# A change to a kernel

A Trainium2 kernel in raw Bass. Each change is traced through the code before it is run; then its result is given, and at the end why.

## The inputs

From the reference program:

~~~python
D_MODEL = 1024
BATCH = 1
SEQ = 256
DEPTH = 1
SC_WIDTH = D_MODEL
CONV_K = 3
GMLP_WIDTH = D_MODEL
GMLP_GROUPS = 8
GMLP_GROUP_DIM = GMLP_WIDTH // GMLP_GROUPS
CHUNK = 128
N_EXPERTS = 32
TOP_K = 4
D_FF = D_MODEL
SWIGLU_LIMIT = 7.0
SWIGLU_ALPHA = 1.702
MOE_BLOCK = 256
NORM_EPS = 1e-6
D_IN = 3 * SC_WIDTH + 2 * GMLP_WIDTH + 2 * D_MODEL
kernel_name = "hybrid_conv_gmlp_moe_adaln_trunk"
_drawn_inputs = setup_inputs
def setup_inputs(seed: int = 0) -> dict:
    key = jax.random.key(seed)
    ks = jax.random.split(key, 19)
    def nrm(k, shape, std):
        return jax.random.normal(k, shape, jnp.float32) * std
    return {
        "x": nrm(ks[0], (BATCH, SEQ, D_MODEL), 1.0),
        "c": nrm(ks[1], (BATCH, D_MODEL), 1.0),
        "w_ada": nrm(ks[2], (DEPTH, D_MODEL, 6 * D_MODEL), 0.5 * D_MODEL ** -0.5),
        "b_ada": nrm(ks[3], (DEPTH, 6 * D_MODEL), 0.1),
        "norm_mix_g": 1.0 + nrm(ks[4], (DEPTH, D_MODEL), 0.05),
        "w_in": nrm(ks[5], (DEPTH, D_MODEL, D_IN), D_MODEL ** -0.5),
        "conv_w": nrm(ks[6], (DEPTH, CONV_K, SC_WIDTH), CONV_K ** -0.5),
        "w_spatial": nrm(ks[7], (DEPTH, GMLP_GROUPS, CHUNK, CHUNK), CHUNK ** -0.5),
        "b_spatial": 1.0 + nrm(ks[8], (DEPTH, GMLP_GROUPS, CHUNK), 0.1),
        "ln_v_g": 1.0 + nrm(ks[9], (DEPTH, GMLP_WIDTH), 0.05),
        "w_out": nrm(ks[10], (DEPTH, D_MODEL, D_MODEL), D_MODEL ** -0.5),
        "norm_ffn_g": 1.0 + nrm(ks[11], (DEPTH, D_MODEL), 0.05),
        "router_w": nrm(ks[12], (DEPTH, D_MODEL, N_EXPERTS), D_MODEL ** -0.5),
        "router_b": nrm(ks[13], (DEPTH, N_EXPERTS), 0.01),
        "w_gate_up": nrm(ks[14], (DEPTH, N_EXPERTS, D_MODEL, 2 * D_FF), D_MODEL ** -0.5),
        "b_gate_up": nrm(ks[15], (DEPTH, N_EXPERTS, 2 * D_FF), 0.02),
        "w_down": nrm(ks[16], (DEPTH, N_EXPERTS, D_FF, D_MODEL), D_FF ** -0.5),
        "b_down": nrm(ks[17], (DEPTH, N_EXPERTS, D_MODEL), 0.02),
        "final_norm_g": 1.0 + nrm(ks[18], (D_MODEL,), 0.05),
    }
def setup_inputs(seed=0):
    import zlib
    import numpy as np
    out = dict(_drawn_inputs(seed))
    spreads = {}
    factors = {'b_spatial': 3.601, 'ln_v_g': 6.097, 'router_b': 11.754, 'b_gate_up': 8.0, 'b_down': 8.0}
    for name, (base, spread) in spreads.items():
        noise = np.random.default_rng([zlib.crc32(name.encode()), seed]).standard_normal(out[name].shape)
        drawn = base * np.exp(spread * noise) if base else spread * noise
        out[name] = __import__('jax').numpy.asarray(drawn.astype(out[name].dtype))
    for name, factor in factors.items():
        out[name] = (out[name] * factor).astype(out[name].dtype)
    return out
~~~

## The kernel

This version passes the check below. Parts that the changes do not touch are left out, as marked.

~~~python
import concourse.bass as bass
from concourse import mybir
from contextlib import ExitStack
def hybrid_trunk(nc, x_in, c_in, w_ada, b_ada, norm_mix_g, w_in, conv_w, w_spatial, b_spatial, ln_v_g,
                 w_out, norm_ffn_g, router_w, router_b, w_gate_up, b_gate_up, w_down, b_down,
                 final_norm_g, out):
    f32, i32, u32 = mybir.dt.float32, mybir.dt.int32, mybir.dt.uint32
    ALU, ACT, AX = mybir.AluOpType, mybir.ActivationFunctionType, mybir.AxisListType
    ds = bass.ds
    P = 128
    DEPTH, D, D_IN = w_in.shape
    T = x_in.shape[1]
    E = router_w.shape[2]
    FF = w_down.shape[2]
    NG = w_spatial.shape[1]
    TOP_K = 4
    LIMIT, ALPHA, EPS = 7.0, 1.702, 1e-6
    TA = T // P
# ... lines 19 to 26 stand in the diff
    SECTIONS = [SC_C, SC_X, SC_B, GATE_A, U_, GATE_B]
    NS = len(SECTIONS)
    UW = KT * HALF
    RING = 8
# ... lines 31 to 39 left out
    with ctx:
        def sb(name, shape, dt=f32):
            return ctx.enter_context(nc.sbuf_tensor(name, shape, dt))
        def sem(name):
            return ctx.enter_context(nc.semaphore(name))
        W = sb("W", [P, SLOTS * UW])
        x_sb = sb("x_sb", [P, TA, D])
        HV = sb("HV", [P, TA, D])
        hT = sb("hT", [P, KT, T])
        mT = sb("mT", [P, KT, T])
        mod = sb("mod", [P, 3, HALF])
        EW = sb("EW", [P, 3 * HALF])
        b_gu = sb("b_gu", [P, HALF])
        ident = sb("ident", [P, P])
        iota = sb("iota", [P, CAP])
        pos = sb("pos", [P, TA, E])
        wts = sb("wts", [P, TA, E])
        cols = sb("cols", [P, 5 * KT])
        stat = sb("stat", [P, 64])
        rounds = sb("rounds", [1, E], i32)
# ... lines 60 to 65 left out
        ws_nat = tmp[:, 0:D].rearrange("p (g s) -> p g s", g=NG)
        bs_all = tmp[:, 3 * D:4 * D].rearrange("p (g t) -> p g t", g=NG)
        wsT = tmp[:, 4 * D:5 * D].rearrange("p (g t) -> p g t", g=NG)
        lng = tmp[:, 5 * D:6 * D]
# ... lines 70 to 76 stand in the diff
        rb = late[:, 7 * P + E:7 * P + 2 * E]
        cT = late[:, 7 * P + 2 * E:7 * P + 2 * E + KT]
# ... lines 79 to 83 left out
        rows = EW[0:5 * KT, HALF:HALF + P]
# ... lines 85 to 92 left out
        topi = mod[:, 0, 12 * E + 16:12 * E + 32].bitcast(u32).rearrange("p (a j) -> p a j", a=TA)
        topf = mod[:, 0, 12 * E + 32:12 * E + 48].rearrange("p (a j) -> p a j", a=TA)
# ... lines 95 to 119 stand in the diff
        s_x = sem("s_x"); s_rows = sem("s_rows"); s_bada = sem("s_bada"); s_gffn = sem("s_gffn")
        s_ws = sem("s_ws"); s_bs = sem("s_bs"); s_lng = sem("s_lng"); s_rw = sem("s_rw")
        s_bgu = sem("s_bgu"); s_bdn = sem("s_bdn"); s_gfin = sem("s_gfin"); s_out = sem("s_out")
# ... lines 123 to 129 stand in the diff
        xnT_done = sem("xnT_done"); rowsT_done = sem("rowsT_done"); cols_ready = sem("cols_ready")
# ... lines 131 to 133 left out
        wsT_done = sem("wsT_done"); wsT_ready = sem("wsT_ready")
# ... lines 135 to 140 left out
        mix_done = sem("mix_done"); gm_done = sem("gm_done"); gm_sb = sem("gm_sb")
        x2_ready = sem("x2_ready"); x2_sq = sem("x2_sq"); x2_var = sem("x2_var"); x2_std = sem("x2_std")
        fs_row = sem("fs_row"); fs_done = sem("fs_done"); fh_done = sem("fh_done")
        h2_ready = sem("h2_ready"); h2T_done = sem("h2T_done"); h2T_act = sem("h2T_act"); h2T_dve = sem("h2T_dve")
# ... lines 145 to 151 stand in the diff
        s_down = [sem(f"s_down{q}") for q in range(4)]
        s_ready = sem("s_ready"); sw_ready = sem("sw_ready"); sel_ready = sem("sel_ready")
        gathered = sem("gathered"); hg_ready = sem("hg_ready"); hTg_done = sem("hTg_done")
        hTg_ready = sem("hTg_ready"); gate_done = sem("gate_done"); gmin_ready = sem("gmin_ready")
        sig_ready = sem("sig_ready"); gs_ready = sem("gs_ready"); swT_done = sem("swT_done")
# ... lines 157 to 168 stand in the diff
        in_v = w_in[0].rearrange("(k p) n -> p k n", p=P)
# ... lines 170 to 181 left out
            return act_order.index((h, s, b)) + 1
# ... lines 183 to 188 stand in the diff
                if kind == "ada":
                    src = ada_v[h, :, :, 4 * HALF * s:4 * HALF * (s + 1)]
                    dst = slot(n % RING).rearrange("p (k n) -> p k n", k=2)
                else:
                    c0 = (s * D if kind == "in" else 0) + h * HALF
                    src = (in_v if kind == "in" else out_v)[:, :, c0:c0 + HALF]
                    dst = slot(n % RING).rearrange("p (k n) -> p k n", k=KT)
# ... lines 196 to 203 left out
            def load_down(e, qs):
                for q in qs:
                    sp.dma_start(w_half(DOWN_SLOT, slice(2 * q, 2 * q + 2)),
                                 dn_v[e, q, :, :, :]).then_inc(s_down[q], 16)
            sp.wait_ge(unit_used, NU - RING + 4)
            load_gate_up(0, 0)
            sp.wait_ge(m_ready, NH * NH)
            load_down(0, (0, 1, 2))
# ... lines 212 to 218 stand in the diff
            with sp.Fori(1, E // 2) as i:
                for r in range(2):
                    e = 2 * i + r
                    sp.wait_ge(passed, e - 1)
                    load_gate_up(e, r)
                    sp.wait_ge(passed, e)
# ... lines 225 to 232 left out
        def _(pool):
            done = [0]
            def one(ins, signal):
                ins.then_inc(pool_step, 1)
                done[0] += 1
                pool.wait_ge(pool_step, done[0])
                if signal is not None:
                    pool.nop().then_inc(signal, 1)
            G_ = nc.gpsimd
            one(G_.memset(ident[:, :], 0.0), None)
            one(G_.affine_select(out=ident[:, :], in_=ident[:, :], compare_op=ALU.not_equal, fill=1.0,
                                 base=0, pattern=[[-1, P]], channel_multiplier=1), c_ident)
# ... lines 245 to 247 left out
            one(G_.affine_select(out=ws_nat, in_=ws_nat, compare_op=ALU.is_ge, fill=0.0,
                                 base=0, pattern=[[0, NG], [-1, P]], channel_multiplier=1), ws_masked)
            one(G_.memset(below, 1.0), None)
# ... lines 251 to 277 stand in the diff
            gf = norm_ffn_g[0].rearrange("(j n) -> j n", j=NH)
            for j in range(NH):
                act.dma_start(gffn[32 * j:32 * j + 32, :], gf[j].partition_broadcast(32)).then_inc(s_gffn, 16)
            act.dma_start(rw, router_w[0].rearrange("(k p) e -> p k e", p=P)).then_inc(s_rw, 16)
            act.dma_start(rb, router_b[0].partition_broadcast(P)).then_inc(s_rw, 16)
            act.dma_start(b_gu[:, :], b_gate_up[0].rearrange("e (j n) -> (e j) n", j=4)).then_inc(s_bgu, 16)
            act.wait_ge(s_x, 16)
# ... lines 285 to 345 left out
            for b in (2, 3):
                A(hT[:, 2 * b:2 * b + 2, :], B[b][:, :].rearrange("p (k t) -> p k t", t=T), ACT.Copy).then_inc(h2T_act, 1)
            act.wait_ge(top_ready, 1)
            for a in range(TA):
                A(topw[:, a, :], top[:, a, 0:TOP_K], ACT.Exp, bias=negm[:, a:a + 1],
                  accum_out=esum[:, a:a + 1]).then_inc(exp_done, 1)
# ... lines 352 to 401 stand in the diff
                    act.wait_ge(x3_var, a + 1)
                    A(stat[:, STD3 + a:STD3 + a + 1], stat[:, VAR3 + a:VAR3 + a + 1], ACT.Sqrt).then_inc(x3_std, 1)
        @block.vector
        def _(dve):
            V = nc.vector
            steps = [0]
            def step(ins):
                steps[0] += 1
                ins.then_inc(dve_step, 1)
                dve.wait_ge(dve_step, steps[0])
            dve.wait_ge(x_sq, TA)
            V.tensor_scalar(stat[:, VAR:VAR + TA], stat[:, SS:SS + TA], 1.0 / D, EPS, ALU.mult, ALU.add).then_inc(x_var, 1)
            dve.wait_ge(x_std, 1)
            step(V.reciprocal(stat[:, RST:RST + TA], stat[:, STD:STD + TA]))
            for a in range(TA):
                V.tensor_scalar(HV[:, a, :], x_sb[:, a, :], stat[:, RST + a:RST + a + 1], None, ALU.mult).then_inc(xn_ready, 1)
            dve.wait_ge(rowsT_done, 1)
# ... lines 419 to 427 stand in the diff
                dve.wait_ge(ada_done, i + 1)
                V.tensor_tensor(mod[:, i, :], B[7][:, :], mod[:, i, :], ALU.add).then_inc(mod_ready, 1)
# ... lines 430 to 434 left out
            V.scalar_tensor_tensor(scm.rearrange("p (j q) -> p j q", j=NH), mt[:, 2:4, :, 0], 1.0,
                                   cols[:, 0:KT].rearrange("p (j q) -> p j q", j=NH), ALU.add, ALU.mult).then_inc(scale_ready, 1)
            dve.wait_ge(scale_ready, 1)
            dve.wait_ge(xnT_done, 1)
# ... lines 439 to 444 stand in the diff
            dve.wait_ge(v_sq, TA)
            V.tensor_scalar(stat[:, VVAR:VVAR + TA], stat[:, VSS:VSS + TA], 1.0 / D, EPS, ALU.mult, ALU.add).then_inc(v_var, 1)
# ... lines 447 to 549 left out
            for a in range(TA):
                V.tensor_reduce(wts[:, a, :], oh[:, a].rearrange("p j e -> p e j"), AX.X, ALU.add).then_inc(wts_ready, 1)
            dve.wait_ge(rank_done, 1)
# ... lines 553 to 642 stand in the diff
            expert(E - 2, 0)
            expert(E - 1, 1, last=True)
            for n in range(TA * NH):
                a, h = n // NH, n % NH
                cs = slice(h * HALF, (h + 1) * HALF)
                dve.wait_ge(y_all, 1)
# ... lines 649 to 652 left out
            for a in range(TA):
# ... lines 654 to 660 left out
                for h in range(NH):
                    cs = slice(h * HALF, (h + 1) * HALF)
                    V.scalar_tensor_tensor(x_sb[:, a, cs], x_sb[:, a, cs], stat[:, RST3 + a:RST3 + a + 1],
                                           slot(GATE_SLOT[0])[:, cs], ALU.mult, ALU.mult).then_inc(o_ready, 1)
        @block.tensor
        def _(pe):
            M = nc.tensor.matmul
            TR = nc.tensor.transpose
            def arrived(n):
                pe.wait_ge(s_slot[n % RING], 16 * (n // RING + 1))
# ... lines 671 to 680 stand in the diff
                    c = T * (k % 2) + P * a
                    t = TR(B[k // 2][:, c:c + P], HV[:, a, k * P:(k + 1) * P], ident[:, :])
            t.then_inc(xnT_done, 1)
            def modulation(i):
# ... lines 685 to 700 left out
                pe.nop().then_inc(ada_done, 1)
            modulation(0)
            pe.wait_ge(mod_ready, 1)
            for q in range(QW):
                t = TR(B[7][:, P * q:P * q + P], mod[:, 0, P * q:P * q + P], ident[:, :])
# ... lines 706 to 712 stand in the diff
# ... lines 713 to 715 left out
                for a in range(TA):
                    for k in range(KT):
                        t = M(B[4 + 2 * h + a][:, :], hT[:, k, a * P:(a + 1) * P], w[:, k, :], start=(k == 0), stop=(k == KT - 1))
# ... lines 719 to 724 stand in the diff
# ... lines 725 to 732 left out
            for h in range(NH):
                for i, s in enumerate(SECTIONS):
                    n = unit_no[("in", s, h)]
                    arrived(n)
# ... lines 737 to 742 stand in the diff
# ... lines 743 to 756 left out
# ... lines 757 to 769 stand in the diff
# ... lines 770 to 776 left out
                pe.nop().then_inc(unit_used, 1)
# ... lines 778 to 789 stand in the diff
                for a in range(TA):
                    c = T * (k % 2) + P * a
# ... lines 792 to 809 left out
            M(B[6][:, E:2 * E], ones, mask[:, 0, :], start=False, stop=True)
            M(B[6][:, 2 * E:3 * E], ones, mask[:, 0, :], start=True, stop=False)
# ... lines 812 to 828 stand in the diff
            t.then_inc(wT_done, 1)
            pe.wait_ge(wT_ready, 1)
# ... lines 831 to 835 left out
            pe.wait_ge(hg_ready, 1)
# ... lines 837 to 923 stand in the diff
                    expert(2 * i + r, r, i + 1)
# ... lines 925 to 936 stand in the diff
# ... lines 937 to 952 left out
~~~

## The check

Each version is built for the chip and then run in the instruction-level simulator with its race detector on. The run must end, and the outputs must be finite and agree with the reference within bounds. A version can fail by a data race, a semaphore race, a deadlock, NaN or inf, wrong values, a read of memory that it has not written, or a refusal by the build. The simulator fills memory that was never written with NaN and refuses most reads of bytes that still belong to an earlier tile.

## Change 1, to the kernel above

~~~diff
--- before.py
+++ after.py
@@ -19,8 +19,12 @@
     KT = D // P
     HALF = 512
     NH = D // HALF
-    CAP = 64
+    CAP = 32
     MAXR = T // CAP
+    NQ = P // CAP
+    QC = D // NQ
+    KQ = QC // P
+    ALL_ROUNDS = T * TOP_K // CAP + E
     QW = HALF // P
     assert DEPTH == 1 and T == 2 * P and D == 2 * HALF and FF == D and NG == KT and E == 32
     SC_X, SC_B, SC_C, U_, V_, GATE_A, GATE_B = range(7)
@@ -70,7 +74,6 @@
         late = tmp[:, 6 * D:8 * D]
         below = late[:, 0:P]
         ones = late[:, P:2 * P]
-        first = late[:, 2 * P:3 * P]
         rw = late[:, 3 * P:3 * P + KT * E].rearrange("p (k e) -> p k e", k=KT)
         cond = late[:, 5 * P:5 * P + KT * 32].rearrange("p (k r) -> p k r", k=KT)
         stack = late[:, 7 * P:7 * P + E]
@@ -95,25 +98,21 @@
         topw = mod[:, 0, 12 * E + 48:12 * E + 56].rearrange("p (a j) -> p a j", a=TA)
         negm = mod[:, 0, 12 * E + 56:12 * E + 58]
         esum = mod[:, 0, 12 * E + 58:12 * E + 60]
-        cnt = [mod[0:1, 0, 12 * E + 64:13 * E + 64], mod[0:1, 0, 13 * E + 64:14 * E + 64]]
+        over = mod[0:1, 0, 0:E * (MAXR - 1)].rearrange("p (e m) -> p e m", e=E)
+        nover = mod[0:1, 0, E * (MAXR - 1):E * MAXR]
         def w_half(n, rows_):
             return slot(n, 2).rearrange("p (k n) -> p k n", k=KT)[:, rows_, :]
         GATE_SLOT, UP_SLOT, DOWN_SLOT = (4, 0), (6, 2), 8
         work = mT[:, :, :].rearrange("p k t -> p (k t)")
         S = work[:, 0:256].rearrange("p (a s) -> p a s", a=TA)
         Sw = work[:, 256:512].rearrange("p (a s) -> p a s", a=TA)
-        SwT = [work[:, 512 + 256 * r:768 + 256 * r] for r in range(2)]
-        hg = work[:, 1024:1536]
-        hTg = work[:, 1536:2048].rearrange("p (q s) -> p q s", q=QW)
-        work2 = hT[:, :, :].rearrange("p k t -> p (k t)")
-        sel = [work2[:, 256 * r:256 * (r + 1)].rearrange("p (j s) -> p j s", j=4) for r in range(2)]
-        actT = work2[:, 512:1024].rearrange("p (q s) -> p q s", q=QW)
-        y = work2[:, 1024:1536]
-        yx = work2[:, 1536:2048]
-        hTx = mod[:, 0, :].rearrange("p (q s) -> p q s", q=QW)
-        SwTx = mod[:, 1, 0:256]
-        kept = mod[:, 1, 256:256 + P]
-        gs, sg, ua = EW[:, 0:HALF], EW[:, HALF:2 * HALF], EW[:, 2 * HALF:3 * HALF]
+        SwT = work[:, 512:512 + T]
+        hg = work[:, 768:768 + QC]
+        hTg = work[:, 1024:1024 + QC].rearrange("p (q s) -> p q s", q=KQ)
+        actT = work[:, 1280:1280 + QC].rearrange("p (q s) -> p q s", q=KQ)
+        sel = [work[:, 1536 + P * r:1536 + P * (r + 1)].rearrange("p (j s) -> p j s", j=4) for r in range(2)]
+        y = hT[:, :, :].rearrange("p k t -> p (k t)")[:, 0:D]
+        gs, sg, ua = EW[:, 0:QC], EW[:, HALF:HALF + QC], EW[:, 2 * HALF:2 * HALF + QC]
         B = [ctx.enter_context(nc.psum_tensor(f"B{n}", [P, HALF], f32)) for n in range(8)]
         Yb = [[B[2 * a + g] for g in range(NH)] for a in range(TA)]
         G, Ub, Db, Xb = B[4], B[5], B[6], B[7]
@@ -123,7 +122,7 @@
         s_slot = [sem(f"s_slot{n}") for n in range(RING)]
         unit_used = sem("unit_used")
         c_ident = sem("c_ident"); c_iota = sem("c_iota"); c_late = sem("c_late"); pool_step = sem("pool_step")
-        ws_masked = sem("ws_masked"); first_kept = sem("first_kept")
+        ws_masked = sem("ws_masked")
         dve_step = sem("dve_step")
         act_step = sem("act_step")
         x_sq = sem("x_sq"); x_var = sem("x_var"); x_std = sem("x_std"); xn_ready = sem("xn_ready")
@@ -145,7 +144,7 @@
         part_done = sem("part_done"); part_ready = sem("part_ready"); lg_done = sem("lg_done")
         top_ready = sem("top_ready"); exp_done = sem("exp_done"); mask_ready = sem("mask_ready")
         wts_ready = sem("wts_ready"); rank_done = sem("rank_done"); wT_done = sem("wT_done")
-        wT_ready = sem("wT_ready"); table_ready = sem("table_ready"); y_zero = sem("y_zero")
+        wT_ready = sem("wT_ready"); table_ready = sem("table_ready"); y_zero = sem("y_zero"); pos_moved = sem("pos_moved"); over_ready = sem("over_ready")
         y_open = sem("y_open")
         s_gate = [[sem(f"s_gate{r}{q}") for q in range(4)] for r in range(2)]
         s_up = [[sem(f"s_up{r}{q}") for q in range(4)] for r in range(2)]
@@ -157,12 +156,6 @@
         swT_ready = sem("swT_ready"); up_done = sem("up_done"); clip_done = sem("clip_done")
         act_ready = sem("act_ready"); actT_done = sem("actT_done"); actT_ready = sem("actT_ready")
         down_done = sem("down_done"); y_ready = sem("y_ready"); passed = sem("passed")
-        x_s = sem("x_s"); x_gath = sem("x_gath"); x_hg = sem("x_hg")
-        x_hTd = sem("x_hTd"); x_hT = sem("x_hT"); x_sw = sem("x_sw"); x_gate = sem("x_gate")
-        x_gmin = sem("x_gmin"); x_sig = sem("x_sig"); x_gs = sem("x_gs"); x_up = sem("x_up")
-        x_clip = sem("x_clip"); x_act = sem("x_act"); x_actTd = sem("x_actTd"); x_actT = sem("x_actT")
-        x_down = sem("x_down"); x_y = sem("x_y"); x_swTd = sem("x_swTd"); x_swT = sem("x_swT")
-        x_end = sem("x_end")
         y_all = sem("y_all"); gf_done = sem("gf_done"); gf_sb = sem("gf_sb"); x3_ready = sem("x3_ready")
         x3_sq = sem("x3_sq"); x3_var = sem("x3_var"); x3_std = sem("x3_std"); o_ready = sem("o_ready")
         ada_v = w_ada[0].rearrange("(q k p) n -> q p k n", k=2, p=P)
@@ -183,6 +176,13 @@
         block = ctx.enter_context(nc.Block())
         @block.sync
         def _(sp):
+            sp.dma_start(x_sb[:, :, :], x_in[0].rearrange("(a p) n -> p a n", p=P)).then_inc(s_x, 16)
+            sp.dma_start(rows[0:KT, :], norm_mix_g[0].rearrange("(k p) -> k p", p=P)).then_inc(s_rows, 16)
+            sp.dma_start(rows[KT:4 * KT, :], conv_w[0].rearrange("j (k p) -> (j k) p", p=P)).then_inc(s_rows, 16)
+            sp.dma_start(rows[4 * KT:5 * KT, :], c_in[0].rearrange("(k p) -> k p", p=P)).then_inc(s_rows, 16)
+            ba = b_ada[0].rearrange("(i j n) -> j i n", i=3, j=4)
+            for j in range(4):
+                sp.dma_start(mod[32 * j:32 * j + 32, :, :], ba[j].partition_broadcast(32)).then_inc(s_bada, 16)
             for n, (kind, s, h) in enumerate(units):
                 if n >= RING:
                     sp.wait_ge(unit_used, n - RING + 1)
@@ -212,7 +212,6 @@
             sp.wait_ge(unit_used, NU)
             load_gate_up(1, 1)
             sp.wait_ge(table_ready, 1)
-            sp.wait_ge(first_kept, 1)
             load_down(0, (3,))
             sp.wait_ge(passed, 1)
             load_down(1, range(4))
@@ -251,27 +250,19 @@
             one(G_.affine_select(out=below, in_=below, compare_op=ALU.is_gt, fill=0.0,
                                  base=0, pattern=[[1, P]], channel_multiplier=-1), None)
             one(G_.memset(ones, 1.0), None)
-            one(G_.memset(first, 0.0), None)
             one(G_.memset(stack, 0.0), None)
             for j in range(4):
                 v = stack[32 * j:32 * j + 32, :]
                 one(G_.affine_select(out=v, in_=v, compare_op=ALU.not_equal, fill=1.0,
-                                     base=0, pattern=[[-1, E]], channel_multiplier=1), None)
-                one(G_.memset(first[32 * j:32 * j + 1, :], 1.0), c_late if j == 3 else None)
+                                     base=0, pattern=[[-1, E]], channel_multiplier=1), c_late if j == 3 else None)
             pool.wait_ge(lg_done, 1)
             one(G_.memset(y, 0.0), y_zero)
-            one(G_.memset(SwT[1], 0.0), y_zero)
-            one(G_.tensor_copy(kept, first), first_kept)
+            one(G_.memset(SwT, 0.0), y_zero)
+            pool.nop().then_inc(y_ready, NQ)
+            pool.nop().then_inc(swT_ready, 1)
         @block.scalar
         def _(act):
             A = nc.scalar.activation
-            act.dma_start(x_sb[:, :, :], x_in[0].rearrange("(a p) n -> p a n", p=P)).then_inc(s_x, 16)
-            act.dma_start(rows[0:KT, :], norm_mix_g[0].rearrange("(k p) -> k p", p=P)).then_inc(s_rows, 16)
-            act.dma_start(rows[KT:4 * KT, :], conv_w[0].rearrange("j (k p) -> (j k) p", p=P)).then_inc(s_rows, 16)
-            act.dma_start(rows[4 * KT:5 * KT, :], c_in[0].rearrange("(k p) -> k p", p=P)).then_inc(s_rows, 16)
-            ba = b_ada[0].rearrange("(i j n) -> j i n", i=3, j=4)
-            for j in range(4):
-                act.dma_start(mod[32 * j:32 * j + 32, :, :], ba[j].partition_broadcast(32)).then_inc(s_bada, 16)
             act.dma_start(ws_nat, w_spatial[0].rearrange("g t s -> t g s")).then_inc(s_ws, 16)
             act.dma_start(bs_all, b_spatial[0].partition_broadcast(P)).then_inc(s_bs, 16)
             act.dma_start(lng, ln_v_g[0].partition_broadcast(P)).then_inc(s_lng, 16)
@@ -352,50 +343,43 @@
             act.wait_ge(wT_done, 1)
             A(wT, B[7][0:E, 0:T], ACT.Copy).then_inc(wT_ready, 1)
             act.wait_ge(gathered, 1)
-            A(hg, Db[:, :], ACT.Copy).then_inc(hg_ready, 1)
-            nx = act.alloc_register("act_rounds")
-            act.reg_mov(nx, 0)
-            def expert(e, r, last=False):
-                act.wait_ge(gmin_ready, e + 1)
+            A(hg, Db[:, 0:QC], ACT.Copy).then_inc(hg_ready, 1)
+            rnd = act.alloc_register("act_round")
+            act.reg_mov(rnd, 0)
+            def one_round(last=False):
+                n = act.snap(rnd, min_val=0, max_val=ALL_ROUNDS)
+                act.wait_ge(gmin_ready, n + 1)
                 A(sg, gs, ACT.Sigmoid, scale=ALPHA).then_inc(sig_ready, 1)
-                act.wait_ge(swT_done, e + 1)
-                A(SwT[r], Xb[:, 0:T], ACT.Copy).then_inc(swT_ready, 1)
                 if not last:
-                    act.wait_ge(gathered, e + 2)
-                    A(hg, Db[:, :], ACT.Copy).then_inc(hg_ready, 1)
-                act.wait_ge(actT_done, e + 1)
-                A(actT, Xb[:, :].rearrange("p (q s) -> p q s", q=QW), ACT.Copy).then_inc(actT_ready, 1)
-                act.wait_ge(down_done, e + 1)
-                A(y, Db[:, :], ACT.Copy).then_inc(y_ready, 1)
+                    act.wait_ge(gathered, n + 2)
+                    A(hg, Db[:, 0:QC], ACT.Copy).then_inc(hg_ready, 1)
+                act.wait_ge(actT_done, n + 1)
+                A(actT, Xb[:, 0:QC].rearrange("p (q s) -> p q s", q=KQ), ACT.Copy).then_inc(actT_ready, 1)
+                act.wait_ge(swT_done, n + 1)
+                A(SwT, Ub[:, 0:T], ACT.Copy).then_inc(swT_ready, 1)
+                act.wait_ge(down_done, n + 1)
+                for g in range(NQ // 2):
+                    A(y[CAP * g:CAP * g + CAP, QC * g:QC * g + QC], Db[CAP * g:CAP * g + CAP, 0:QC], ACT.Copy).then_inc(y_ready, 1)
+                act.reg_add(rnd, rnd, 1)
+            def expert(e, last=False):
                 more = act.value_load(rounds[0:1, ds(e, 1)], min_val=0, max_val=MAXR - 1)
                 with act.If(more > 0):
                     with act.Fori(0, more):
-                        n = act.snap(nx, min_val=0, max_val=(MAXR - 1) * E)
-                        act.wait_ge(x_gath, n + 1)
-                        A(hg, Xb[:, :], ACT.Copy).then_inc(x_hg, 1)
-                        act.wait_ge(x_gmin, n + 1)
-                        A(sg, gs, ACT.Sigmoid, scale=ALPHA).then_inc(x_sig, 1)
-                        act.wait_ge(x_actTd, n + 1)
-                        A(actT, Xb[:, :].rearrange("p (q s) -> p q s", q=QW), ACT.Copy).then_inc(x_actT, 1)
-                        act.wait_ge(x_swTd, n + 1)
-                        A(SwTx, Xb[:, 0:T], ACT.Copy).then_inc(x_swT, 1)
-                        act.wait_ge(x_down, n + 1)
-                        A(yx, Db[:, :], ACT.Copy).then_inc(x_y, 1)
-                        act.wait_ge(x_end, n + 1)
-                        act.reg_add(nx, nx, 1)
+                        one_round()
+                one_round(last)
             act.wait_ge(table_ready, 1)
             with act.Fori(0, E // 2 - 1) as i:
                 for r in range(2):
-                    expert(2 * i + r, r)
-            expert(E - 2, 0)
-            expert(E - 1, 1, last=True)
+                    expert(2 * i + r)
+            expert(E - 2)
+            expert(E - 1, last=True)
             for h in range(NH):
                 act.wait_ge(gf_done, h + 1)
                 A(HV[:, 0, h * HALF:(h + 1) * HALF], B[4 + h][:, :], ACT.Copy).then_inc(gf_sb, 1)
             for n in range(TA * NH):
                 act.wait_ge(x3_ready, n + 1)
                 a, h = n // NH, n % NH
-                A(sg if n % 2 else gs, x_sb[:, a, h * HALF:(h + 1) * HALF], ACT.Square,
+                A(EW[:, HALF * (n % 2):HALF * (n % 2) + HALF], x_sb[:, a, h * HALF:(h + 1) * HALF], ACT.Square,
                   accum_out=stat[:, SS3 + 2 * a + h:SS3 + 2 * a + h + 1]).then_inc(x3_sq, 1)
                 act.wait_ge(x3_sq, n + 1)
                 if n % NH == NH - 1:
@@ -419,9 +403,6 @@
             V.tensor_copy(cols[:, :], B[6][:, 0:5 * KT]).then_inc(cols_ready, 1)
             dve.wait_ge(silu_done, 1)
             V.tensor_copy(cond, cT.unsqueeze(2).broadcast_to([P, KT, 32])).then_inc(cond_ready, 1)
-            dve.wait_ge(wsT_done, 1)
-            for b in range(2):
-                V.tensor_copy(wsT[:, 4 * b:4 * b + 4, :], B[4 + b][:, :].rearrange("p (g t) -> p g t", t=P)).then_inc(wsT_ready, 1)
             def add_bias(i):
                 if i == 0:
                     dve.wait_ge(s_bada, 64)
@@ -439,6 +420,9 @@
             for k in range(KT // 2):
                 V.tensor_scalar(hT[:, k, :], B[k // 2][:, T * (k % 2):T * (k % 2) + T],
                                 scm[:, k:k + 1], shm[:, k:k + 1], ALU.mult, ALU.add).then_inc(hT_dve, 1)
+            dve.wait_ge(wsT_done, 1)
+            for b in range(2):
+                V.tensor_copy(wsT[:, 4 * b:4 * b + 4, :], B[2 + b][:, :].rearrange("p (g t) -> p g t", t=P)).then_inc(wsT_ready, 1)
             dve.wait_ge(v_gelu, TA * NH)
             step(V.tensor_tensor(stat[:, NMU:NMU + TA], stat[:, VS:VS + 4:2], stat[:, VS + 1:VS + 4:2], ALU.add))
             V.tensor_scalar(stat[:, NMU:NMU + TA], stat[:, NMU:NMU + TA], -1.0 / D, None, ALU.mult).then_inc(v_mu, 1)
@@ -553,90 +537,64 @@
             step(V.scalar_tensor_tensor(pos[:, :, :], B[6][:, 0:TA * E].rearrange("p (a e) -> p a e", a=TA), 1.0, mask, ALU.add, ALU.mult))
             step(V.tensor_scalar(pos[:, :, :], pos[:, :, :], -1.0, None, ALU.add))
             dve.wait_ge(wts_ready, TA)
-            def select(e, dst, signal):
-                for a in range(TA):
-                    o = dst[:, a, :].rearrange("p (g s) -> p g s", g=NH)
-                    V.tensor_scalar(o, iota[:, :].unsqueeze(1).broadcast_to([P, NH, CAP]),
-                                    pos[:, a, ds(e, 1)], None, ALU.is_equal).then_inc(signal, 1)
-            def select_weighted(e, signal):
-                for a in range(TA):
-                    o = Sw[:, a, :].rearrange("p (g s) -> p g s", g=NH)
-                    V.tensor_scalar(o, iota[:, :].unsqueeze(1).broadcast_to([P, NH, CAP]),
-                                    pos[:, a, ds(e, 1)], wts[:, a, ds(e, 1)], ALU.is_equal, ALU.mult).then_inc(signal, 1)
+            def select(e):
+                for a in range(TA):
+                    V.tensor_scalar(S[:, a, :].rearrange("p (g s) -> p g s", g=NQ), iota[:, :].unsqueeze(1).broadcast_to([P, NQ, CAP]),
+                                    pos[:, a, ds(e, 1)], None, ALU.is_equal).then_inc(s_ready, 1)
+            def select_weighted(e):
+                for a in range(TA):
+                    V.tensor_scalar(Sw[:, a, :].rearrange("p (g s) -> p g s", g=NQ), iota[:, :].unsqueeze(1).broadcast_to([P, NQ, CAP]),
+                                    pos[:, a, ds(e, 1)], wts[:, a, ds(e, 1)], ALU.is_equal, ALU.mult).then_inc(sw_ready, 1)
             def select_bias(e, r):
                 V.tensor_copy(sel[r], ident[:, ds(4 * e, 4)].unsqueeze(2).broadcast_to([P, 4, CAP])).then_inc(sel_ready, 1)
-            select(0, S, s_ready)
-            select_weighted(0, sw_ready)
+            dve.wait_ge(c_iota, 1)
+            dve.wait_ge(c_ident, 1)
+            select(0)
+            step(V.scalar_tensor_tensor(over, B[6][0:1, TA * E:TA * E + E].unsqueeze(2).broadcast_to([1, E, MAXR - 1]), 1.0 / CAP,
+                                        iota[0:1, 1:MAXR].unsqueeze(1).broadcast_to([1, E, MAXR - 1]), ALU.mult, ALU.is_gt))
+            step(V.tensor_reduce(nover, over, AX.X, ALU.add))
+            V.tensor_copy(rounds[:, :], nover).then_inc(table_ready, 1)
+            select_weighted(0)
             select_bias(0, 0)
-            top_cnt = B[6][0:1, TA * E:TA * E + E]
-            step(V.tensor_scalar(cnt[0], top_cnt, float(CAP), None, ALU.is_gt))
-            src = 0
-            for m in range(2, MAXR):
-                o = cnt[1 - src] if m < MAXR - 1 else rounds[:, :]
-                ins = V.scalar_tensor_tensor(o, top_cnt, float(CAP * m), cnt[src], ALU.is_gt, ALU.add)
-                if m < MAXR - 1:
-                    step(ins)
-                else:
-                    ins.then_inc(table_ready, 1)
-                src = 1 - src
             dve.wait_ge(hTg_done, 1)
-            V.tensor_copy(hTg, G[:, :].rearrange("p (q s) -> p q s", q=QW)).then_inc(hTg_ready, 1)
-            nx = dve.alloc_register("dve_rounds")
-            dve.reg_mov(nx, 0)
+            V.tensor_copy(hTg, G[:, 0:QC].rearrange("p (q s) -> p q s", q=KQ)).then_inc(hTg_ready, 1)
+            rnd = dve.alloc_register("dve_round")
+            dve.reg_mov(rnd, 0)
             dve.wait_ge(table_ready, 1)
+            def one_round(e, r, follower, last=False):
+                n = dve.snap(rnd, min_val=0, max_val=ALL_ROUNDS)
+                if not last:
+                    dve.wait_ge(sw_ready, TA * n + TA)
+                    V.tensor_scalar(pos[:, :, ds(e, 1)], pos[:, :, ds(e, 1)], -float(CAP), None, ALU.add).then_inc(pos_moved, 1)
+                    dve.wait_ge(gathered, n + 1)
+                    dve.wait_ge(pos_moved, n + 1)
+                    select(follower)
+                dve.wait_ge(gate_done, n + 1)
+                V.tensor_scalar(gs, G[:, 0:QC], LIMIT, None, ALU.min).then_inc(gmin_ready, 1)
+                dve.wait_ge(sig_ready, n + 1)
+                V.tensor_tensor(gs, gs, sg, ALU.mult).then_inc(gs_ready, 1)
+                dve.wait_ge(up_done, n + 1)
+                V.tensor_scalar(ua, Ub[:, 0:QC], LIMIT, -LIMIT, ALU.min, ALU.max).then_inc(clip_done, 1)
+                dve.wait_ge(gs_ready, n + 1)
+                dve.wait_ge(clip_done, n + 1)
+                V.scalar_tensor_tensor(ua, ua, 1.0, gs, ALU.add, ALU.mult).then_inc(act_ready, 1)
+                if not last:
+                    dve.wait_ge(hTg_done, n + 2)
+                    V.tensor_copy(hTg, G[:, 0:QC].rearrange("p (q s) -> p q s", q=KQ)).then_inc(hTg_ready, 1)
+                    dve.wait_ge(swT_done, n + 1)
+                    select_weighted(follower)
+                    if follower is not e:
+                        select_bias(follower, 1 - r)
+                dve.wait_ge(down_done, n + 1)
+                for g in range(NQ // 2, NQ):
+                    V.tensor_copy(y[CAP * g:CAP * g + CAP, QC * g:QC * g + QC], Db[CAP * g:CAP * g + CAP, 0:QC]).then_inc(y_ready, 1)
+                dve.reg_add(rnd, rnd, 1)
             def expert(e, r, last=False):
-                if not last:
-                    dve.wait_ge(gathered, e + 1)
-                    select(e + 1, S, s_ready)
-                dve.wait_ge(gate_done, e + 1)
-                V.tensor_scalar(gs, G[:, :], LIMIT, None, ALU.min).then_inc(gmin_ready, 1)
-                if not last:
-                    dve.wait_ge(swT_done, e + 1)
-                    select_weighted(e + 1, sw_ready)
-                    select_bias(e + 1, 1 - r)
-                dve.wait_ge(sig_ready, e + 1)
-                V.tensor_tensor(gs, gs, sg, ALU.mult).then_inc(gs_ready, 1)
-                dve.wait_ge(up_done, e + 1)
-                hw = HALF // 2
-                for c in range(2):
-                    V.tensor_scalar(ua[:, c * hw:(c + 1) * hw], Ub[:, c * hw:(c + 1) * hw], LIMIT, -LIMIT, ALU.min, ALU.max).then_inc(clip_done, 1)
-                dve.wait_ge(gs_ready, e + 1)
-                for c in range(2):
-                    cs = slice(c * hw, (c + 1) * hw)
-                    dve.wait_ge(clip_done, 2 * e + 1 + c)
-                    V.scalar_tensor_tensor(ua[:, cs], ua[:, cs], 1.0, gs[:, cs], ALU.add, ALU.mult).then_inc(act_ready, 1)
-                if not last:
-                    dve.wait_ge(hTg_done, e + 2)
-                    V.tensor_copy(hTg, G[:, :].rearrange("p (q s) -> p q s", q=QW)).then_inc(hTg_ready, 1)
                 more = dve.value_load(rounds[0:1, ds(e, 1)], min_val=0, max_val=MAXR - 1)
                 with dve.If(more > 0):
                     with dve.Fori(0, more):
-                        n = dve.snap(nx, min_val=0, max_val=(MAXR - 1) * E)
-                        dve.wait_ge(gathered, e + (1 if last else 2))
-                        V.tensor_scalar(pos[:, :, ds(e, 1)], pos[:, :, ds(e, 1)], -float(CAP), None, ALU.add).then_inc(x_clip, 1)
-                        dve.wait_ge(x_clip, 2 * n + 1)
-                        for a in range(TA):
-                            o = S[:, a, :].rearrange("p (g s) -> p g s", g=NH)
-                            V.tensor_scalar(o, iota[:, :].unsqueeze(1).broadcast_to([P, NH, CAP]),
-                                            pos[:, a, ds(e, 1)], None, ALU.is_equal).then_inc(x_s, 1)
-                        dve.wait_ge(x_gath, n + 1)
-                        for a in range(TA):
-                            o = S[:, a, :].rearrange("p (g s) -> p g s", g=NH)
-                            V.tensor_scalar(o, iota[:, :].unsqueeze(1).broadcast_to([P, NH, CAP]),
-                                            pos[:, a, ds(e, 1)], wts[:, a, ds(e, 1)], ALU.is_equal, ALU.mult).then_inc(x_sw, 1)
-                        dve.wait_ge(x_hTd, n + 1)
-                        V.tensor_copy(hTx, Xb[:, :].rearrange("p (q s) -> p q s", q=QW)).then_inc(x_hT, 1)
-                        dve.wait_ge(x_gate, n + 1)
-                        V.tensor_scalar(gs, G[:, :], LIMIT, None, ALU.min).then_inc(x_gmin, 1)
-                        dve.wait_ge(x_sig, n + 1)
-                        V.tensor_tensor(gs, gs, sg, ALU.mult).then_inc(x_gs, 1)
-                        dve.wait_ge(x_up, n + 1)
-                        V.tensor_scalar(ua, Ub[:, :], LIMIT, -LIMIT, ALU.min, ALU.max).then_inc(x_clip, 1)
-                        dve.wait_ge(x_gs, n + 1)
-                        dve.wait_ge(x_clip, 2 * n + 2)
-                        V.scalar_tensor_tensor(ua, ua, 1.0, gs, ALU.add, ALU.mult).then_inc(x_act, 1)
-                        dve.wait_ge(x_end, n + 1)
-                        dve.reg_add(nx, nx, 1)
+                        one_round(e, r, e)
+                one_round(e, r, e + 1, last)
             with dve.Fori(0, E // 2 - 1) as i:
                 for r in range(2):
                     expert(2 * i + r, r)
@@ -671,10 +629,6 @@
             pe.wait_ge(c_ident, 1)
             pe.wait_ge(s_rows, 48)
             TR(B[6][:, 0:5 * KT], rows, ident[0:5 * KT, 0:5 * KT]).then_inc(rowsT_done, 1)
-            pe.wait_ge(ws_masked, 1)
-            for g in range(NG):
-                t = TR(B[4 + g // 4][:, P * (g % 4):P * (g % 4) + P], ws_nat[:, g, :], ident[:, :])
-            t.then_inc(wsT_done, 1)
             pe.wait_ge(xn_ready, TA)
             for k in range(KT):
                 for a in range(TA):
@@ -706,7 +660,6 @@
             t.then_inc(modT_done, 1)
             pe.wait_ge(hT_dve, KT // 2)
             pe.wait_ge(hT_act, KT // 2)
-            pe.wait_ge(wsT_ready, 2)
             for h in range(NH):
                 n = unit_no[("in", V_, h)]
                 arrived(n)
@@ -719,6 +672,10 @@
                     t.then_inc(v_done, 1)
                 pe.wait_ge(v_done, TA * (h + 1))
                 pe.nop().then_inc(unit_used, 1)
+            pe.wait_ge(ws_masked, 1)
+            for g in range(NG):
+                t = TR(B[2 + g // 4][:, P * (g % 4):P * (g % 4) + P], ws_nat[:, g, :], ident[:, :])
+            t.then_inc(wsT_done, 1)
             def spatial(c):
                 if c == 0:
                     pe.wait_ge(v_ready, TA)
@@ -737,6 +694,8 @@
                     w = slot(n % RING).rearrange("p (k n) -> p k n", k=KT)
                     for b in range(2):
                         m = 2 * (NS * h + i) + b
+                        if m == 2:
+                            pe.wait_ge(wsT_ready, 2)
                         if m >= 4 and m < 6:
                             pe.wait_ge(v_gelu, m - 3)
                         if m >= 6:
@@ -757,13 +716,15 @@
                     pe.wait_ge(sec_done, 2 * (NS * h + i) + 2)
                     pe.nop().then_inc(unit_used, 1)
                 modulation(1 + h)
+            def spread(dst, i, j, signal):
+                M(dst[:, :], ident[:, 32 * j:32 * j + 1].broadcast_to([P, P]), mod[:, i, :], start=True, stop=True).then_inc(signal, 1)
             pe.wait_ge(c_late, 1)
             pe.wait_ge(mod_ready, 2)
             pe.wait_ge(sec_act, act_bank(NH - 1, GATE_B, 1))
             pe.wait_ge(sec_dve, dve_bank(NH - 1, SC_B, 1))
             pe.wait_ge(sp_used, NG // 2)
             for j in range(NH):
-                M(B[4 + j][:, :], first[32 * j:32 * j + 32, :], mod[32 * j:32 * j + 32, 1, :], start=True, stop=True).then_inc(gm_done, 1)
+                spread(B[4 + j], 1, j, gm_done)
             pe.wait_ge(m_ready, NH * NH)
             for h in range(NH):
                 n = unit_no[("out", 0, h)]
@@ -778,12 +739,10 @@
                 if h == 0:
                     pe.wait_ge(fs_row, 1)
                     for j in range(NH):
-                        M(B[6 + j][:, :], first[32 * j:32 * j + 32, :], mod[32 * j:32 * j + 32, 2, :], start=True, stop=True).then_inc(fs_done, 1)
+                        spread(B[6 + j], 2, j, fs_done)
                     pe.wait_ge(gm_sb, NH)
                     for j in range(NH):
-                        p0 = 32 * (2 + j)
-                        M(B[4 + j][:, :], first[p0:p0 + 32, :], mod[p0:p0 + 32, 1, :], start=True, stop=True,
-                          tile_position=(p0, 0)).then_inc(fh_done, 1)
+                        spread(B[4 + j], 1, 2 + j, fh_done)
             pe.wait_ge(x2_ready, TA * NH)
             for k in range(KT):
                 pe.wait_ge(h2_ready, TA if k < KT // 2 else TA * NH)
@@ -812,17 +771,17 @@
             M(B[6][:, 2 * E:3 * E], ones, mask[:, 1, :], start=False, stop=True).then_inc(rank_done, 1)
             pe.wait_ge(table_ready, 1)
             pe.wait_ge(s_ready, TA)
-            def gather(dst, signal):
-                for a in range(TA):
-                    for g in range(NH):
-                        t = M(dst[CAP * g:CAP * g + CAP, :], S[:, a, CAP * g:CAP * g + CAP], HV[:, a, g * HALF:(g + 1) * HALF],
+            def gather():
+                for a in range(TA):
+                    for g in range(NQ):
+                        t = M(Db[CAP * g:CAP * g + CAP, 0:QC], S[:, a, CAP * g:CAP * g + CAP], HV[:, a, g * QC:(g + 1) * QC],
                               start=(a == 0), stop=(a == TA - 1))
-                t.then_inc(signal, 1)
+                t.then_inc(gathered, 1)
             def turn(dst, src, signal):
-                for q in range(QW):
+                for q in range(KQ):
                     t = TR(dst[:, P * q:P * q + P], src[:, P * q:P * q + P], ident[:, :])
                 t.then_inc(signal, 1)
-            gather(Db, gathered)
+            gather()
             pe.wait_ge(wts_ready, TA)
             for a in range(TA):
                 t = TR(B[7][0:E, a * P:(a + 1) * P], wts[:, a, :], ident[:, :])
@@ -837,87 +796,60 @@
             turn(G, hg, hTg_done)
             pe.wait_ge(y_zero, 2)
             pe.wait_ge(s_bgu, 16)
-            nx = pe.alloc_register("pe_rounds")
-            pe.reg_mov(nx, 0)
-            def project(dst, hsrc, r, w0, j0, sems, count):
-                for g in range(NH):
-                    M(dst[CAP * g:CAP * g + CAP, :], sel[r][:, j0 + g, :], b_gu[:, :], start=True, stop=False)
+            rnd = pe.alloc_register("pe_round")
+            pe.reg_mov(rnd, 0)
+            def stream(dst, src, w0, arrived_, count, first):
                 for k in range(KT):
-                    if k % 2 == 0 and sems is not None:
-                        pe.wait_ge(sems[k // 2], count)
-                    for g in range(NH):
-                        t = M(dst[CAP * g:CAP * g + CAP, :], hsrc[:, k % QW, CAP * (k // QW):CAP * (k // QW) + CAP],
-                              w_half(w0, k)[:, g * HALF:(g + 1) * HALF], start=False, stop=(k == KT - 1))
+                    if k % 2 == 0:
+                        pe.wait_ge(arrived_[k // 2], count)
+                    for g in range(NQ):
+                        t = M(dst[CAP * g:CAP * g + CAP, 0:QC], src[:, k % KQ, CAP * (k // KQ):CAP * (k // KQ) + CAP],
+                              w_half(w0, k)[:, g * QC:(g + 1) * QC], start=(first and k == 0), stop=(k == KT - 1))
                 return t
-            def down(count):
-                for k in range(KT):
-                    if k % 2 == 0 and count is not None:
-                        pe.wait_ge(s_down[k // 2], count)
-                    for g in range(NH):
-                        t = M(Db[CAP * g:CAP * g + CAP, :], actT[:, k % QW, CAP * (k // QW):CAP * (k // QW) + CAP],
-                              w_half(DOWN_SLOT, k)[:, g * HALF:(g + 1) * HALF], start=(k == 0), stop=(k == KT - 1))
+            def bias(dst, r, j0):
+                for g in range(NQ):
+                    M(dst[CAP * g:CAP * g + CAP, 0:QC], sel[r][:, j0 + g // 2, :], b_gu[:, QC * (g % 2):QC * (g % 2) + QC],
+                      start=True, stop=False)
+            def scatter(a):
+                for h in range(NH):
+                    t = M(Yb[a][h][:, :], SwT[:, a * P:(a + 1) * P], y[:, h * HALF:(h + 1) * HALF],
+                          start=False, stop=True, skip_group_check=True)
                 return t
-            def scatter(yt, st):
-                for a in range(TA):
-                    for g in range(NH):
-                        t = M(Yb[a][g][:, :], st[CAP * g:CAP * g + CAP, a * P:(a + 1) * P], yt[CAP * g:CAP * g + CAP, :],
-                              start=False, stop=True, skip_group_check=True)
-                return t
+            def one_round(e, r, uses, last=False):
+                n = pe.snap(rnd, min_val=0, max_val=ALL_ROUNDS)
+                pe.wait_ge(sel_ready, e + 1)
+                pe.wait_ge(hTg_ready, n + 1)
+                bias(G, r, 0)
+                stream(G, hTg, GATE_SLOT[r], s_gate[r], 16 * uses, False).then_inc(gate_done, 1)
+                pe.wait_ge(swT_ready, n + 1)
+                bias(Ub, r, 2)
+                stream(Ub, hTg, UP_SLOT[r], s_up[r], 16 * uses, False).then_inc(up_done, 1)
+                pe.wait_ge(y_ready, NQ * n + NQ)
+                if not last:
+                    pe.wait_ge(s_ready, TA * n + 2 * TA)
+                    gather()
+                scatter(0)
+                pe.wait_ge(act_ready, n + 1)
+                turn(Xb, ua, actT_done)
+                if not last:
+                    pe.wait_ge(hg_ready, n + 2)
+                    turn(G, hg, hTg_done)
+                scatter(1)
+                pe.wait_ge(sw_ready, TA * n + TA)
+                for a in range(TA):
+                    t = TR(Ub[:, a * P:(a + 1) * P], Sw[:, a, :], ident[:, :])
+                t.then_inc(swT_done, 1)
+                pe.wait_ge(actT_ready, n + 1)
+                stream(Db, actT, DOWN_SLOT, s_down, 16 * (e + 1), True).then_inc(down_done, 1)
+                pe.reg_add(rnd, rnd, 1)
+                return n
             def expert(e, r, uses, last=False):
-                pe.wait_ge(hTg_ready, e + 1)
-                pe.wait_ge(sel_ready, e + 1)
-                project(G, hTg, r, GATE_SLOT[r], 0, s_gate[r], 16 * uses).then_inc(gate_done, 1)
-                pe.wait_ge(sw_ready, TA * (e + 1))
-                pe.wait_ge(actT_ready, e)
-                for a in range(TA):
-                    t = TR(Xb[:, a * P:(a + 1) * P], Sw[:, a, :], ident[:, :])
-                t.then_inc(swT_done, 1)
-                pe.wait_ge(y_ready, e)
-                pe.wait_ge(swT_ready, e)
-                scatter(y, SwT[1 - r])
-                pe.wait_ge(act_ready, 2 * e)
-                project(Ub, hTg, r, UP_SLOT[r], 2, s_up[r], 16 * uses).then_inc(up_done, 1)
-                if not last:
-                    pe.wait_ge(s_ready, TA * (e + 2))
-                    gather(Db, gathered)
-                pe.wait_ge(swT_ready, e + 1)
-                for q in range(QW):
-                    if q % 2 == 0:
-                        pe.wait_ge(act_ready, 2 * e + q // 2 + 1)
-                    t = TR(Xb[:, P * q:P * q + P], ua[:, P * q:P * q + P], ident[:, :])
-                t.then_inc(actT_done, 1)
-                if not last:
-                    pe.wait_ge(hg_ready, e + 2)
-                    turn(G, hg, hTg_done)
-                pe.wait_ge(actT_ready, e + 1)
-                down(16 * (e + 1)).then_inc(down_done, 1)
                 more = pe.value_load(rounds[0:1, ds(e, 1)], min_val=0, max_val=MAXR - 1)
                 with pe.If(more > 0):
                     with pe.Fori(0, more):
-                        n = pe.snap(nx, min_val=0, max_val=(MAXR - 1) * E)
-                        pe.wait_ge(y_ready, e + 1)
-                        if not last:
-                            pe.wait_ge(hTg_ready, e + 2)
-                        pe.wait_ge(x_s, TA * n + TA)
-                        gather(Xb, x_gath)
-                        pe.wait_ge(x_hg, n + 1)
-                        turn(Xb, hg, x_hTd)
-                        pe.wait_ge(x_hT, n + 1)
-                        project(G, hTx, r, GATE_SLOT[r], 0, None, 0).then_inc(x_gate, 1)
-                        project(Ub, hTx, r, UP_SLOT[r], 2, None, 0).then_inc(x_up, 1)
-                        pe.wait_ge(x_act, n + 1)
-                        turn(Xb, ua, x_actTd)
-                        pe.wait_ge(x_actT, n + 1)
-                        pe.wait_ge(x_sw, TA * n + TA)
-                        for a in range(TA):
-                            t = TR(Xb[:, a * P:(a + 1) * P], S[:, a, :], ident[:, :])
-                        t.then_inc(x_swTd, 1)
-                        down(None).then_inc(x_down, 1)
-                        pe.wait_ge(x_swT, n + 1)
-                        pe.wait_ge(x_y, n + 1)
-                        scatter(yx, SwTx).then_inc(x_end, 1)
-                        pe.reg_add(nx, nx, 1)
-                pe.wait_ge(down_done, e + 1)
+                        one_round(e, r, uses)
+                n = one_round(e, r, uses, last)
+                pe.wait_ge(down_done, n + 1)
                 pe.nop().then_inc(passed, 1)
             with pe.Fori(0, E // 2 - 1) as i:
                 for r in range(2):
@@ -925,12 +857,12 @@
             expert(E - 2, 0, E // 2)
             expert(E - 1, 1, E // 2, last=True)
             for j in range(NH):
-                p0 = 32 * (2 + j)
-                M(B[4 + j][:, :], kept[p0:p0 + 32, :], mod[p0:p0 + 32, 2, :], start=True, stop=True,
-                  tile_position=(p0, 0)).then_inc(gf_done, 1)
-            pe.wait_ge(y_ready, E)
-            pe.wait_ge(swT_ready, E)
-            scatter(y, SwT[1]).then_inc(y_all, 1)
+                spread(B[4 + j], 2, 2 + j, gf_done)
+            n = pe.snap(rnd, min_val=0, max_val=ALL_ROUNDS)
+            pe.wait_ge(y_ready, NQ * n + NQ)
+            pe.wait_ge(swT_ready, n + 1)
+            scatter(0)
+            scatter(1).then_inc(y_all, 1)
 _INS = ["x", "c", "w_ada", "b_ada", "norm_mix_g", "w_in", "conv_w", "w_spatial", "b_spatial", "ln_v_g",
         "w_out", "norm_ffn_g", "router_w", "router_b", "w_gate_up", "b_gate_up", "w_down", "b_down",
         "final_norm_g"]
~~~

### Trace

1. The diff, in order.
 - Constants: `CAP` 64→32, so `MAXR`=8, `NQ`=4, `QC`=256, `KQ`=2, `ALL_ROUNDS`=1024/32+32=64.
 - `first` and `kept` go. `over` and `nover` are placed in `mod[0:1, 0, 0:256]`.
 - `S`, `Sw`, `SwT`, `hg`, `hTg`, `actT`, `sel` share mT. `y` is hT columns 0:1024.
 - Semaphores: the `x_*` set and `first_kept` go; `pos_moved` and `over_ready` come.
 - Sync queue: takes the x, rows and b_ada loads, and loses the `first_kept` wait.
 - Pool: zeroes `y` and `SwT`, then adds 4 to `y_ready` and 1 to `swT_ready`.
 - ACT, DVE, PE: extra rounds become ordinary rounds counted by `rnd`.
 - The `wsT` transposes move to B2/B3 after V. `spread` replaces the `first` matmuls.

2. Layout of `work`, width 2048: S 0:256, Sw 256:512, SwT 512:768, hg 768:1024, hTg 1024:1280, actT 1280:1536, sel[0] 1536:1664, sel[1] 1664:1792. Nothing overlaps. `y` needs 1024 columns of the 2048 in hT. Could Pool's zeroing hit live h2T data? It follows `pool.wait_ge(lg_done, 1)`, the end of the router logits. `over` takes 32*7=224 columns and `nover` 224:256. They are written after DVE waits on `wts_ready` and `rank_done`, and after the `pos` steps, so the `oh` and `mask` readers are finished wherever they lie in that row.

3. Moved loads: the semaphores and totals stay 16, 48 and 64. The ACT wait on `s_x` and the PE wait on `s_rows` remain. A different issuing queue changes no destination. Closed.

4. `wsT` move. PE has waited `hT_dve` and `hT_act` at 4 each before V, so xnT in B0..B3 has been read. V writes B4..B7. Then B2 and B3 take the transposes. DVE copies after `wsT_done`, and PE waits `wsT_ready` 2 at m==2, before the section banks go past B0/B1. Did the removed wait guard B4..B7? The only readers it named were the `wsT` copies, which now read B2/B3. The earlier DVE reads (`cols`, bias, scale) precede `hT_dve`. Could ACT overwrite `ws_nat` early? The gelu and square lines are left out, but `v_mu` comes after the DVE wait on `wsT_done`, so anything behind the mean is ordered.
 DVE waits for `wsT_done` before it serves `v_gelu`; the V matmuls need nothing from it. No cycle.

5. `spread`: lhsT is `ident[:, 32*j:32*j+1]` broadcast to 128 columns, so out[m,n] is the sum over k of ident[k,32j]*mod[k,i,n] = mod[32j,i,n]. That is the row `first` picked. K is now 128, so every partition of `mod[:, i, :]` is read. All four 32-blocks are written by `ba[j].partition_broadcast(32)` plus the modulation. Does a later printed line spoil rows 1 or 2? `SwTx` and `kept` are gone, so none does. `gm_done` follows `mod_ready` 2, and the row-2 read follows `fs_row`. `ident` is not part of `late`, so the down load into slot 8 no longer needs `first_kept`. The other readers in `late` finish before `table_ready`.

6. Rounds table: count/32 > m for m=1..7, summed. Count 0 or 32 gives 0, 33 gives 1, 256 gives 7: ceil(count/32)-1. `iota[0:1, 1:8]` lies within 32 columns. The loop bound `MAXR - 1` is 7. The PSUM read of B6 precedes `table_ready`, and PE waits for that before the gather writes Db, the same bank.

7. Arithmetic. Gather: Db partitions 32g..32g+31 get slots 0..31 of columns 256g..256g+255. After `turn`, hTg[p,q,32g+s] holds column 256g+128q+p. `stream` at k takes q=k%2, g=k//2: k=5 gives q=1, g=2, column 640+p, which matches row 5*128+p. Bias columns 256g of the gate are j=g//2, offset 256*(g%2). Output starts 0/32/64/96 are column tiles the Trainium skill's TensorE page allows. `start=True` clears one bank by written quadrant, so the four groups do not clear each other. `y` is block diagonal with zeros elsewhere, SwT holds the weights four times, and the K=128 scatter gives each column block once.

8. Round 0 on PE: `sel_ready` 1, `hTg_ready` 1, gate into G; `swT_ready` 1 comes from Pool, up into Ub; `y_ready` 4 from Pool; `s_ready` 4 = 2 first + 2 from this round. Gather, scatter(0) with zeros, `act_ready` 1, turn into Xb, `hg_ready` 2, turn into G, scatter(1), `sw_ready` 2, transposes into Ub, `actT_ready` 1, down into Db.
 DVE: `sw_ready` 2, pos moved, `gathered` 1, select, gate, up, `hTg_done` 2, `swT_done` 1, `down_done` 1. ACT: gmin, `gathered` 2, actT, SwT, down. Each order follows PE's order; no cycle.

9. Round n=10: `y_ready` 44 = 4 from Pool + 10*(2 ACT + 2 DVE). Can an early increment from one engine stand in for a missing one? Neither engine can produce round 10's increments before `down_done` 11, which lies behind this wait, so 44 needs all of them. `swT_ready` 11 = 1 + 10. Pool's increments come before ACT's first through PE's own wait. Last: the final snap N gives `y_ready` 4N+4 and `swT_ready` N+1, both reached; N is at most 64.

10. Buffers. Db: gather overwrites it after the old `y` copies (`y_ready`); down overwrites it after `hg_ready` n+2. G: turned after `act_ready`, so the gate read is over; biased next after `hTg_ready`. Ub: transposed after the clip, reused after `swT_ready`. Xb: reused after `actT_ready`. SwT and `y` are rewritten after `swT_done` and `down_done`, both issued behind the scatters; the skill states matmuls complete in program order. S is rewritten after `gathered`, Sw after `swT_done`, sel[1-r] after the previous expert.

11. New concurrent access: ACT copies Db partitions 0..63 while DVE copies 64..127 of the same bank. Is this a bank conflict? The Trainium skill's PSUM page says that different 32-partition quadrants of one bank may be accessed together and measured clean. The quadrants are 0,1 against 2,3. The SBUF destinations are disjoint partitions.

12. Repeated expert: pos drops by 32 only after `sw_ready` 2n+2, so the old Sw used the old pos; the new S and Sw both use the moved one. Unselected tokens stay negative. `follower is not e` leaves sel alone in extra rounds, and `sel_ready` e+1 counts once per expert. The last expert's extra rounds use the non-last form on all three engines, then one last round without gather, select or the turn into G. Counts agree.

13. Weight loads: `passed` follows the last round's `down_done`, so slots are held through every extra round; `s_gate` and `s_down` waits stay met when repeated.

14. Forecast: no failing path was found. The riskiest new access is the split read of Db, closed by its disjoint quadrants. What remains is a Pool nop adding 4, a zero-step stationary operand, more snapped registers, and the unseen lines. A pass is expected.

Verdict before the run: it passes the check (chance of passing: 77 in 100).

### Result

The version failed with a data race.

~~~text
PsumBankConflict: PSUM bank conflict (core 0): PE WRITE(B5) and the earlier Activation READ(B5) both use PSUM bank 5, partitions 0-31, and nothing orders them: the earlier instruction is Activation instruction #326 and engine PE is only synchronized with Activation instructions through #325.
Prior Instruction I-676 : ACT Activation wait:S[swT_done]>=R[Activation_tmp_669] out=[dt.float32@mT_set+512:[[2048, 128], [1, 256]]] in=[dt.float32@B5_set:[[512, 128], [1, 256]], 0, 1, 0] func=ActivationFunctionType.Copy  update:S[swT_ready]++1
Current Instruction I-3611 :  PE Matmult out=[dt.float32@B5_set:[[512, 128], [1, 512]]] in=[dt.float32@mod_set+1024:[[1536, 128], [1, 512]], dt.float32@ident_set+96:[[128, 128], [0, 128]]] start_tensor_calc=True stop_tensor_calc=True tile_size=(128, 128) tile_position=(0, 0)  update:S[gf_done]++1
~~~

## Trying a fix

The message puts ACT's `A(SwT, Ub[:, 0:T], ACT.Copy)` (reads B5, `update:S[swT_ready]++1`) against PE's full-bank write of B5 with `update:S[gf_done]++1`, the closing `spread(B[4 + j], 2, 2 + j, gf_done)` at j=1. `Ub` is B5. In the last round PE waits `actT_ready`, which covers ACT only up to the copy before this one, issues down and waits `down_done`, which says nothing of ACT's `SwT` copy. The spread then precedes `pe.wait_ge(swT_ready, n + 1)`. The change set this off by moving the `Sw` transposes from Xb into Ub; step 10 checked reuse only inside rounds. PE must take the final `swT_ready` wait before the spreads. B4 needs nothing more: `act_ready` covers its last gate read. Inside a round, `bias(Ub, r, 2)` already waits.

~~~diff
--- before.py
+++ after.py
@@ -857,9 +857,9 @@
             expert(E - 2, 0, E // 2)
             expert(E - 1, 1, E // 2, last=True)
+            n = pe.snap(rnd, min_val=0, max_val=ALL_ROUNDS)
+            pe.wait_ge(swT_ready, n + 1)
             for j in range(NH):
                 spread(B[4 + j], 2, 2 + j, gf_done)
-            n = pe.snap(rnd, min_val=0, max_val=ALL_ROUNDS)
             pe.wait_ge(y_ready, NQ * n + NQ)
-            pe.wait_ge(swT_ready, n + 1)
             scatter(0)
             scatter(1).then_inc(y_all, 1)
~~~

After N rounds `swT_ready` reaches N+1, one from Pool and N from ACT, so the moved wait covers the last read of B5. That ACT copy needs only `swT_done`, already issued by PE, so no cycle arises; `y_ready` still guards the final scatters. No count or space changes. The failure came near the end of PE's stream, which leaves the final scatters and the closing norm, partly left out, as the remaining risk. Chance of passing: 88 in 100.

The patched version passed the check.

The pass confirms that the final `swT_ready` wait, placed above the spreads, orders the write of B5 after ACT's copy, a cure; the patched version was not run on a chip. The moved wait also holds back the spread into B4, which did not need it. The forecast's "needs only `swT_done`" is too narrow: ACT's in-order queue also puts the copy behind `gmin_ready` and `actT_done`, both already met when PE passes `actT_ready`.

## Why change 1 failed

The deciding rule, in the Trainium skill's PSUM page, is that two engines' accesses to one bank and quadrant must be ordered. Before the change the weighted selection went into `Xb`, B7, and DVE's clip was the last reader of B5, covered by PE's `act_ready` or `x_act` wait.

The page measured an overlap as error 1004 with wrong data. Whether a chip meets it here is not run: 32 down matmuls of 256 columns come between, against roughly 0.4 µs for the copy, but no semaphore guarantees that order.

The trace in hindsight. Step 10 went wrong: "Ub: transposed after the clip, reused after `swT_ready`." It assumed that the next writer of the bank is always the next round's `bias(Ub, r, 2)`. Step 5 checked `spread` for values and for mod rows, not for who last read the banks it overwrites at the end. Step 9 looked at the final `swT_ready` N+1 as a count only, not at its place below `spread`. Apart from the race, the formula of step 6, ceil(count/32)-1, is wrong for a count of 0, where it gives -1; the table gives 0, as the step lists.

The printed diff shows the order: the closing loop over `gf_done` stands before both waits, and in `one_round` ACT's `actT` copy stands before its `SwT` copy. Step 14 repeated the gap by naming the split read of Db as the riskiest access. The patched version changes only the place of the snap and of that one wait.

To carry over. When a change sends a per-round PSUM result to another bank, find the next writer of that bank after the last round as well as in the next round, and check that something orders each such write after the read: a wait on the reader's own signal, or on a later one that can come only after the read has completed.
